# A change to a kernel

A Trainium2 kernel in raw Bass. Each change is traced through the code before it is run; then its result is given, and at the end why.

## The inputs

From the reference program:

~~~python
D_MODEL = 1024
BATCH = 1
SEQ = 512
DEPTH = 1
D_MIX = D_MODEL
ATTN_HEADS = 8
HEAD_DIM = 64
D_ATTN = ATTN_HEADS * HEAD_DIM
CONV_GROUPS = 8
D_CONV = D_MIX - D_ATTN
CONV_WIDTH = 3
IDX_HEADS = 8
IDX_DIM = 64
MAX_TOPK = 256
Q_BLOCK = 128
PEER_HEADS = 8
PEER_KEYS = 128
PEER_EXPERTS = PEER_KEYS * PEER_KEYS
PEER_HALF = 128
PEER_QDIM = 2 * PEER_HALF
PEER_TOPK = 16
EPS = 1e-6
SPLITS = [D_ATTN, D_ATTN, D_ATTN, D_CONV, D_CONV, D_CONV, IDX_HEADS * IDX_DIM, IDX_DIM, IDX_HEADS]
D_IN = sum(SPLITS)
CHUNK = 64
A_HEADS = 8
A_HEAD_DIM = 64
A_WIDTH = A_HEADS * A_HEAD_DIM
A_LEFT_CHUNKS = 8
A_BAND = (A_LEFT_CHUNKS + 1) * CHUNK
A_REL_CLIP = 256
A_N_REL = (CHUNK - 1) + A_REL_CLIP + 1
B_HEADS = 4
B_HEAD_DIM = 128
B_WIDTH = B_HEADS * B_HEAD_DIM
B_CONV = 4
C_WINDOWS = (2, 4, 8, 16)
C_GROUPS = 4
C_GROUP_DIM = 128
C_WIDTH = C_GROUPS * C_GROUP_DIM
N_BRANCH = 3
D_IN_2 = 3 * A_WIDTH + 4 * B_WIDTH + 2 * B_HEADS + C_WIDTH + N_BRANCH * D_MODEL
MOE_GROUPS = 4
def setup_inputs(seed=0):
    out = dict(first_inputs(seed))
    for name, value in second_inputs(seed + 1).items():
        if name != "x":
            out[name + "_2"] = value
    for name, value in third_inputs(seed + 2).items():
        if name != "x":
            out[name + "_3"] = value
    return out
def setup_inputs(seed=0):
    import zlib
    import numpy as np
    out = dict(_drawn_inputs(seed))
    spreads = {}
    factors = {'q_norm_w': 4.012,
     'k_norm_w': 4.426,
     'conv_b': 3.709,
     'gdn_dt_bias_2': 5.288,
     'norm_gain_3': 8.0,
     'w_in_3': 5.509,
     'b_forget_3': 8.0,
     'fox_qk_gain_3': 8.0,
     'moba_qk_gain_3': 8.0,
     'swa_qk_gain_3': 8.0,
     'sinks_3': 64.0,
     'w_out_3': 5.464,
     'rel_bias_3': 8.0}
    for name, (base, spread) in spreads.items():
        noise = np.random.default_rng([zlib.crc32(name.encode()), seed]).standard_normal(out[name].shape)
        drawn = base * np.exp(spread * noise) if base else spread * noise
        out[name] = __import__('jax').numpy.asarray(drawn.astype(out[name].dtype))
    for name, factor in factors.items():
        out[name] = (out[name] * factor).astype(out[name].dtype)
    return out
~~~

## The kernel

This version passes the check below. Parts that the changes do not touch are left out, as marked.

~~~python
import math
from contextlib import ExitStack
import numpy as np
import concourse.bass as bass
from concourse import mybir
ALU = mybir.AluOpType
ACT = mybir.ActivationFunctionType
AX = mybir.AxisListType.X
F32 = mybir.dt.float32
U32 = mybir.dt.uint32
I32 = mybir.dt.int32
F32R = mybir.dt.float32r
P = 128
L = 512
NT = L // P
D = 1024
KD = D // P
# ... lines 18 to 34 left out
    def sem(self, name):
        s = self.nc.alloc_semaphore(f"{self.tag}_{name}")
        self.sems.append(s)
        return s
# ... lines 39 to 45 left out
        self.eng, self.sem, self.n = eng, sem, 0
# ... lines 47 to 55 left out
def tile(t):
    return slice(t * P, (t + 1) * P)
# ... lines 58 to 80 left out
    return st.sb(name + "_high", shape, F32R), st.sb(name + "_low", shape, F32R)
HEADS, HD = 8, 64
DA = HEADS * HD
# ... lines 84 to 99 stand in the diff
        v = st.sb("v", [P, 2, PT])
        ix = st.sb("ix", [P, 2, PT], U32)
        ixf = st.sb("ixf", [P, 2, PT])
        combo = st.sb("combo", [P, PT * PT])
        ts = st.sb("ts", [P, 2, PT])
        pos = st.sb("pos", [P, PT], U32)
        part = st.sb("part", [P, 2, PT], U32)
        partf = st.sb("partf", [P, 2, PT])
        pick = st.sb("pick", [P, 2, PT, PT])
        ef = st.sb("ef", [P, 2, PT])
        shift = st.sb("shift", [P, 2, PT])
        z = st.sb("z", [P, 1])
        uv = st.sb("uv", [P, R, 2, D])
        act_in = st.sb("act_in", [P, 2, PT])
# ... lines 114 to 120 stand in the diff
        uv_in = [st.sem(f"uv_in{i}") for i in range(R)]
        dotted, gelued, softened, weighed = st.sem("dotted"), st.sem("gelued"), st.sem("softened"), st.sem("weighed")
# ... lines 123 to 140 stand in the diff
            def _(pool):
                for g in range(G):
                    pool.wait_ge(chosen, g + 1)
                    for n in range(g * PT, (g + 1) * PT):
                        side, i = of_head(n)
                        if n >= R:
                            pool.wait_ge(added, n - R + 1)
                        pool.indirect_dma_start(uv[:, n % R, :, :].rearrange("p a d -> p (a d)"), None, A["peer_uv"],
                                                bass.IndirectOffsetOnAxis(ap=experts[:, side, i:i + 1], axis=0))\
# ... lines 150 to 168 stand in the diff
                        mm = nc.tensor.matmul(banks[h % 4][:, tile(j)], pqT[:, 2 * h + j, tile(0)], skT[:, 2 * h + j, :],
                                              start=True, stop=True)
                    mm.then_inc(scored, 1)
                def later_scores(t):
                    for b in range(4):
                        pe.wait_ge(moved, b + 5 if t == 1 else PH + 4 * (t - 2) + b + 1)
                        for j in range(4):
                            mm = nc.tensor.matmul(banks[b][:, tile(j)], pqT[:, 4 * b + j, tile(t)],
                                                  skT[:, 4 * b + j, :], start=True, stop=True)
                        mm.then_inc(scored, 1)
                def add_row(n):
                    t, m = place(n)
                    pe.wait_ge(diagonal, n + 1)
                    pe.wait_ge(uv_in[n % R], 16 * (n // R + 1))
                    for j in range(2):
# ... lines 184 to 202 stand in the diff
                        later_scores(1)
                for t in range(1, NT):
                    if t >= 2:
# ... lines 206 to 211 left out
            def _(act):
                def scores(t):
                    if t >= 2:
                        act.wait_ge(used, PH * (t - 1))
                    for b in range(4):
                        act.wait_ge(scored, PH + 4 * (t - 1) + b + 1)
                        nc.scalar.activation(s[:, t % 2, 4 * b:4 * b + 4, :], banks[b][:, :]
                                             .rearrange("p (j k) -> p j k", j=4), ACT.Copy).then_inc(moved, 1)
                def exponentials(g):
# ... lines 221 to 264 stand in the diff
                    if h == 5 and 1 <= t < NT - 1:
                        scores(t + 1)
            @block.vector
            def _(dve):
# ... lines 269 to 284 left out
                def keys(g):
                    t, h = divmod(g, PH)
                    dve.wait_ge(moved, PH + 4 * (t - 1) + h // 2 + 1 if t else h + 1)
                    yield from top16([(s[:, t % 2, 2 * h + a, :], v[:, a, :], ix[:, a, :]) for a in range(2)])
                    chain.step(nc.vector.tensor_copy(ixf[:, :, :], ix[:, :, :]))
                    nc.vector.tensor_tensor(combo[:, :].rearrange("p (i j) -> p i j", i=PT),
                                            v[:, 0, :].unsqueeze(2).broadcast_to([P, PT, PT]),
                                            v[:, 1, :].unsqueeze(1).broadcast_to([P, PT, PT]),
# ... lines 293 to 301 left out
                    for a in range(2):
                        chain.step(nc.vector.tensor_tensor(
                            pick[:, a], partf[:, a, :].unsqueeze(2).broadcast_to([P, PT, PT]),
                            C["iota16"].unsqueeze(1).broadcast_to([P, PT, PT]), ALU.is_equal))
                        yield
                    chain.join()
                    for a in range(2):
                        chain.step(nc.vector.tensor_tensor(
                            pick[:, a], pick[:, a], ixf[:, a, :].unsqueeze(1).broadcast_to([P, PT, PT]), ALU.mult))
# ... lines 311 to 314 left out
                    chain(nc.vector.scalar_tensor_tensor(ef[:, 0], ef[:, 0], float(PK), ef[:, 1], ALU.mult, ALU.add))
# ... lines 316 to 323 left out
                def softmax(g):
                    dve.wait_ge(exped, g + 1)
                    chain(nc.vector.reduce_sum(z[:, 0:1], shift[:, g % 2, :], AX))
                    chain(nc.vector.reciprocal(z[:, :], z[:, :]))
                    nc.vector.tensor_scalar(weights[:, g % 2, :], shift[:, g % 2, :], z[:, 0:1], None, ALU.mult)\
# ... lines 329 to 336 stand in the diff
                def dot(n):
                    t, m = place(n)
                    side, i = of_head(n)
                    dve.wait_ge(uv_in[n % R], 16 * (n // R + 1))
                    nc.vector.tensor_tensor_reduce(uv[:, n % R, 0, :], uv[:, n % R, 0, :], h2[:, t, :], 1.0, 0.0,
                                                   ALU.mult, ALU.add, act_in[:, side, i:i + 1]).then_inc(dotted, 1)
                def collect(t):
                    dve.wait_ge(added, (t + 1) * E)
                    for j in range(2):
                        nc.vector.tensor_copy(out[:, t, j * BANK:(j + 1) * BANK], acc[t % 2][j][:, :])\
# ... lines 347 to 352 left out
                def finish(steps):
                    for _ in steps:
                        pass
                finish(keys(0))
                for g in range(G):
                    t, h = divmod(g, PH)
                    coming = keys(g + 1) if g + 1 < G else iter(())
                    for i in range(PT):
                        n = g * PT + i
# ... lines 362 to 369 stand in the diff
                    if h == 2 and t:
                        collect(t - 1)
                    if t == NT - 1 and 3 <= h < 3 + NT - 1:
                        if h == 3:
# ... lines 374 to 380 stand in the diff
                    chain.step(nc.vector.tensor_tensor(out[:, NT - 1, side], acc[(NT - 1) % 2][j][:, :], gate_row[:, side], ALU.mult))
                chain.join()
                chain(nc.vector.tensor_tensor(x[:, NT - 1, :], x[:, NT - 1, :], out[:, NT - 1, :], ALU.add))
def first_mixer(nc, A, C, x, gate2):
    W = A["w_in"]
    KB = 1024
    with Stage(nc, "firsts") as st:
        arena = Arena(nc, st, 175 * KB)
# ... lines 389 to 396 left out
        h2 = arena.at(0, "h2", [P, NT, D])
        mod = arena.at(16 * KB, "mod", [P, 4, D])
        RAW = 3
        raw = arena.at(32 * KB, "raw", [P, RAW, 1024])
# ... lines 401 to 405 left out
        h2T = arena.at(72 * KB, "h2T", [P, KD, L])
# ... lines 407 to 432 left out
        pieces, starts, ends, now = [], [], [], 0.0
# ... lines 434 to 445 left out
        big, mid, spare, side = ([st.ps(f"{n}{i}") for i in range(2)] for n in ("acc", "mid", "spare", "side"))
# ... lines 447 to 449 left out
        high_done, low_done, bank_done = st.sem("w_high"), st.sem("w_low"), st.sem("bank_done")
        part_used, out_done = st.sem("part_used"), st.sem("out_done")
# ... lines 452 to 460 left out
        def wait_used(eng, p):
# ... lines 462 to 466 left out
            else:
                eng.wait_ge(out_done, 4)
# ... lines 469 to 489 left out
        def loads(sp_queue):
            yield -500.0
            sp_queue.dma_start(c_col[:, :], A["c_col"]).then_inc(c_in, 16)
            for n in range(8):
# ... lines 494 to 496 left out
                if n == 0:
                    sp_queue.dma_start(norm_row[:, :], A["norm1_w"].broadcast_to([P, D])).then_inc(rows_in, 16)
                    sp_queue.dma_start(mod1[:, :, :], A["b_ada"][:, 0:2 * D].rearrange("o (a n) -> o a n", a=2)
                                       .broadcast_to([P, 2, D])).then_inc(rows_in, 16)
                if 1 <= n <= 4:
                    sp_queue.dma_start(x[:, n - 1, :], A["x"][tile(n - 1), :]).then_inc(x_in[n - 1], 16)
            sp_queue.dma_start(C["all"], A["consts"]).then_inc(consts_in, 16)
            yield -60.0
            for dst, name in ((cw[:, :, :], "conv_w_col"), (cb[:, :], "conv_b_col"), (cgain[:, :], "conv_norm_col"),
                              (again[:, :], "attn_norm_col"), (qk_gain[:, :], "qk_norm_cols")):
                sp_queue.dma_start(dst, A[name]).then_inc(small_in, 16)
            for i, r in enumerate((2, 4, 3, 5)):
                sp_queue.dma_start(mod[:, i, :], A["b_ada"][:, r * D:(r + 1) * D].broadcast_to([P, D])).then_inc(mod_in, 16)
            yield 20.0
            sp_queue.wait_ge(rows_normed, NT)
            sp_queue.dma_start(norm_row[:, :], A["norm2_w"].broadcast_to([P, D])).then_inc(norm2_in, 16)
        def ada_in(sp_queue):
            for q in range(8 * (N_ADA - 4)):
                yield ada_key(q - 2) + 1.0
                if q >= 2:
                    sp_queue.wait_ge(ada_used, q - 1)
                j, k = 4 + q // 8, q % 8
                sp_queue.dma_start(ada_raw[:, q % 2, :], A["w_ada"][tile(k), column(j)]).then_inc(ada2_in[q % 2], 16)
            yield ada_key(8 * (N_ADA - 4)) + 8.0
            sp_queue.wait_ge(ada_out, N_ADA)
            sp_queue.dma_start(gate2, mod[0:1, 3, :]).then_inc(gate2_out, 16)
        def ada_tensor(pe):
# ... lines 524 to 534 left out
            for j in range(4, N_ADA):
# ... lines 536 to 542 left out
                nc.tensor.matmul(side[j % 2][:, :], C["ones"], ada_acc(j), start=True, stop=True).then_inc(ada_done, 1)
# ... lines 544 to 637 left out
        def weights_in(sp_queue):
            for p, piece in enumerate(pieces):
                yield -90.0 if p < RAW else starts[p - RAW] + 0.3 if p < HALF1 else split_key(p - RAW) + 2.0
                if p >= RAW:
                    sp_queue.wait_ge(low_done, p - RAW + 1)
                dst = raw[:, p % RAW, 0:piece["kb"] * piece["w"]].rearrange("p (k n) -> p k n", k=piece["kb"])
                sp_queue.dma_start(dst, piece["src"].rearrange("(k p) n -> p k n", p=P)).then_inc(loaded[p % RAW], 16)
# ... lines 645 to 653 left out
        def rounded(act):
            for p, piece in enumerate(pieces):
# ... lines 656 to 669 left out
                nc.scalar.activation(parts_of(p)[0], raw[:, p % RAW, 0:size], ACT.Copy).then_inc(high_done, 1)
        def rests(dve):
            for p, piece in enumerate(pieces):
# ... lines 673 to 676 left out
                nc.vector.tensor_tensor(wl, raw[:, p % RAW, 0:size], wh.bitcast(F32), ALU.subtract).then_inc(low_done, 1)
        def products(pe):
            for p, piece in enumerate(pieces[:HALF1]):
                name, m = piece["group"]
                yield starts[p]
                pe.wait_ge(low_done, p + 1)
# ... lines 683 to 686 left out
                if name == "out":
# ... lines 688 to 693 left out
                    for t in range(NT):
# ... lines 695 to 702 left out
                        if m == 3:
                            mm.then_inc(out_done, 1)
# ... lines 705 to 717 left out
            for t in range(NT):
                yield starts[HALF1] + 5.6 * t
                if t == 0:
                    pe.wait_ge(y_rooted, NT)
                    pe.wait_ge(scaled, n_works)
                    pe.wait_ge(low_done, len(pieces))
# ... lines 724 to 732 left out
                mm.then_inc(out_done, 1)
# ... lines 734 to 738 left out
        use = {g: i for i, g in enumerate(users)}
# ... lines 740 to 901 left out
        at = done_key("k", 3) + 19.0
# ... lines 903 to 1105 left out
        def spare_vector(dve):
# ... lines 1107 to 1113 left out
            for key, _, what, i in sorted(later):
# ... lines 1115 to 1141 left out
                else:
                    dve.wait_ge(y_normed, i + 1)
                    for b in range(4):
                        dve.wait_ge(y_high, 4 * i + b + 1)
                        nc.vector.scalar_tensor_tensor(yT[1][:, b, tile(i)], yr[:, b, tile(i)], again[:, b:b + 1],
                                                       yT[0][:, b, tile(i)].bitcast(F32), ALU.mult, ALU.subtract)\
# ... lines 1148 to 1153 stand in the diff
            return ends[HALF1 - 1] - 4.2 + 1.4 * t + 0.2
        def half1_key(t):
            return starts[HALF1] + 5.6 * (t + 1)
        def closed_vector(dve):
# ... lines 1158 to 1162 left out
            for key, what, t in sorted(later):
                yield key
                if what < 2:
                    n = NT * what + t
                    part = slice(BANK * what, BANK * what + BANK)
                    dve.wait_ge(out_done, n + 1)
# ... lines 1169 to 1178 left out
                elif what == 3:
# ... lines 1180 to 1184 left out
                    nc.vector.tensor_tensor(h2[:, t, :], h2[:, t, :], mod[:, 2, :], ALU.add).then_inc(h2_ready, 1)
                else:
                    dve.wait_ge(h2_turned, t + 1)
                    nc.vector.tensor_copy(h2T[turned_part(NT - 1, 1)], four(half0_banks[t % 4])).then_inc(h2_last, 1)
        def closed_scalar(act):
# ... lines 1190 to 1195 left out
            for key, what, t in sorted(later):
# ... lines 1197 to 1208 left out
                else:
# ... lines 1210 to 1212 left out
                    nc.scalar.activation(h2T[turned_part(t, half)], four(half0_banks[n % 4]), ACT.Copy).then_inc(h2_moved, 1)
        def closed_tensor(pe):
            for n in range(2 * NT):
# ... lines 1216 to 1220 left out
                for b in range(4):
                    tr = nc.tensor.transpose(half0_banks[n % 4][:, tile(b)], h2[:, t, tile(4 * half + b)], C["ident"])
                tr.then_inc(h2_turned, 1)
        with nc.Block(no_gpsimd_drain=True) as block:
            @block.sync
# ... lines 1226 to 1231 stand in the diff
                      closed_tensor(pe))
            @block.scalar
            def _(act):
                weave(rows_scalar(act), rounded(act), emptied_by_scalar(act), conv_scalar(act), spare_scalar(act),
                      rel_scalar(act), soft_scalar(act), closed_scalar(act))
            @block.vector
            def _(dve):
                weave(ada_vector(dve), rows_vector(dve), rests(dve), conv_vector(dve), spare_vector(dve), rel_vector(dve),
# ... lines 1240 to 1257 stand in the diff
BW = BH * BD
WINDOWS = (2, 4, 8, 16)
PADW = max(WINDOWS)
GROUPS, PER_GROUP = 4, 8
NE = GROUPS * PER_GROUP
FF = 512
# ... lines 1264 to 1292 left out
    at = np.clip(distances(), -(CH - 1), A_CLIP) + CH - 1
# ... lines 1294 to 1307 left out
        A[n] = row(I[n + "_2"])
# ... lines 1309 to 1314 left out
        self.nc, self.tag, self.base = nc, st.tag, -(-nc.sbuf_base // 32) * 32
        st.sb("arena", [P, size // 4])
    def at(self, offset, name, shape, dt=F32):
        return self.nc.alloc_sbuf_tensor_at(f"{self.tag}_{name}", list(shape), dt, offset=self.base + offset)
# ... lines 1319 to 1334 left out
def mixers(nc, A, C, x):
    W = A["w_in_2"]
    KB = 1024
    with Stage(nc, "mixers") as st:
# ... lines 1339 to 1345 left out
        arena = Arena(nc, st, 175 * KB)
        xT = (arena.at(0, "xT_high", [P, KD, L], F32R), arena.at(16 * KB, "xT_low", [P, KD, L], F32R))
        yT_parts = (arena.at(0, "yT_high", [P, KD, L], F32R), arena.at(16 * KB, "yT_low", [P, KD, L], F32R))
        RAW = 3
        raw = arena.at(32 * KB, "raw", [P, RAW, 1024])
        high, low = (arena.at((44 + 8 * i) * KB, n, [P, 2, 1024], F32R) for i, n in enumerate(("high", "low")))
        at, qkv = 60 * KB, []
# ... lines 1353 to 1360 left out
        k_tm, v_tm, qkT, wT, uu, dec, Lm, QK, T, TT, Lx0, Lx1, kb, vb, S = work.values()
# ... lines 1362 to 1370 left out
        gate = {2: arena.at(late, "gate2", [P, KD, L]), 0: arena.at(late + 24 * KB, "gate0", [P, KD, L]),
# ... lines 1372 to 1386 left out
        pieces, starts, now = [], [], 0.0
# ... lines 1388 to 1429 left out
        high_done, low_done, bank_done = st.sem("w_high"), st.sem("w_low"), st.sem("bank_done")
# ... lines 1431 to 1433 left out
        gated = {n: st.sem(f"gate{n}_ready") for n in (0, 1, 2)}
# ... lines 1435 to 1443 left out
        part_used, out_done, closed = st.sem("part_used"), st.sem("out_done"), st.sem("closed")
# ... lines 1445 to 1463 left out
        def wait_used(eng, p):
# ... lines 1465 to 1469 left out
            else:
                eng.wait_ge(out_done, 4 * (i // 4) + 4)
        def wait_multiplied(eng, name, m):
            eng.wait_ge(bank_done, number[name, m] + 1)
        def weights_in(sp):
            for p, piece in enumerate(pieces):
                yield -100.0 if p < RAW else starts[max(0, p - RAW - 1)] + 0.3
                if p >= RAW:
                    sp.wait_ge(low_done, p - RAW + 1)
                dst = raw[:, p % RAW, 0:piece["kb"] * piece["w"]].rearrange("p (k n) -> p k n", k=piece["kb"])
                sp.dma_start(dst, piece["src"].rearrange("(k p) n -> p k n", p=P)).then_inc(loaded[p % RAW], 16)
        def products(pe):
            ready = {"o2": (pooled_low, 4), "o0": (band_low, 4), "o1": (delta_low, BH)}
            for p, piece in enumerate(pieces):
# ... lines 1484 to 1486 left out
                pe.wait_ge(low_done, p + 1)
# ... lines 1488 to 1490 left out
                for i, (name, m) in enumerate(piece["groups"]):
                    n = number[name, m]
                    if name == "out":
                        half, kp = divmod(m, 4)
                        pe.wait_ge(y_low, 2 * kp + 2)
                        for t in range(NT):
# ... lines 1497 to 1502 left out
                            if kp == 3:
                                mm.then_inc(out_done, 1)
# ... lines 1505 to 1537 left out
        def rounded(act):
            for p, piece in enumerate(pieces):
# ... lines 1540 to 1544 left out
                nc.scalar.activation(high[:, p % 2, 0:size], raw[:, p % RAW, 0:size], ACT.Copy).then_inc(high_done, 1)
        def rests(dve):
            for p, piece in enumerate(pieces):
# ... lines 1548 to 1550 left out
                nc.vector.tensor_tensor(low[:, p % 2, 0:size], raw[:, p % RAW, 0:size],
                                        high[:, p % 2, 0:size].bitcast(F32), ALU.subtract).then_inc(low_done, 1)
# ... lines 1553 to 1589 left out
        def gates_opened(act):
            for i in (2, 0, 1):
# ... lines 1592 to 1595 left out
                for part in range(2):
                    yield group_key[number[f"gate{i}", 4 * part + 3]] + 0.15
                    wait_emptied(act, f"gate{i}", 4 * part + 3)
# ... lines 1599 to 1636 left out
        def rows_closed(dve):
            for n in range(2 * NT):
                half, t = divmod(n, NT)
                yield group_key[number["out", 4 * half + 3]] - 4.0 + 1.5 * t
                dve.wait_ge(out_done, n + 1)
# ... lines 1642 to 1988 left out
        PE_STEPS, LV = 18, len(LEVELS) - 1
# ... lines 1990 to 2082 left out
        def delta_scalar(act, s):
            d, hs = stream_sems[s], slice(SH * s, SH * s + SH)
# ... lines 2085 to 2087 left out
            for t in range(NT):
                base = PE_STEPS * t
                yield hop(s, t, 1)
                act.wait_ge(d["pe"], base + 1)
# ... lines 2092 to 2094 left out
                act.wait_ge(d["pe"], base + 2)
# ... lines 2096 to 2100 left out
                act.wait_ge(d["pe"], base + 3)
                nc.scalar.activation(qkT[:, hs, :], half_bank(two), ACT.Copy).then_inc(d["qkT"], 1)
                for j in range(LV):
                    yield hop(s, t, 10 + 4 * j)
                    act.wait_ge(d["pe"], base + 4 + 2 * j)
                    nc.scalar.activation(X[:, hs, :], half_bank(two), ACT.Copy).then_inc(d["x"], 1)
                yield hop(s, t, 30)
                act.wait_ge(d["pe"], base + 14)
                nc.scalar.activation(wT[:, hs, :], half_bank(two), ACT.Copy).then_inc(d["wT"], 1)
                for c in range(2):
                    half = slice(CH * c, CH * c + CH)
                    yield hop(s, t, 34 + 4 * c)
                    act.wait_ge(d["pe"], base + 16 + 2 * c)
# ... lines 2114 to 2126 left out
        def delta_vector(dve, s):
            d, heads, hs = stream_sems[s], range(SH * s, SH * s + SH), slice(SH * s, SH * s + SH)
# ... lines 2129 to 2138 left out
            for t in range(NT):
                base = PE_STEPS * t
# ... lines 2141 to 2165 left out
                dve.wait_ge(d["pe"], base + 3)
# ... lines 2167 to 2181 left out
                for j in range(LV):
                    yield hop(s, t, 12 + 4 * j)
                    dve.wait_ge(d["pe"], base + 5 + 2 * j)
# ... lines 2185 to 2197 left out
                dve.wait_ge(d["pe"], base + 14)
                nc.vector.tensor_copy(uu[:, hs, :], half_bank(one)).then_inc(d["uu"], 1)
                dve.wait_ge(d["uu"], t + 1)
                for c in range(2):
                    half = slice(CH * c, CH * c + CH)
                    yield hop(s, t, 32 + 4 * c)
                    dve.wait_ge(d["pe"], base + 15 + 2 * c)
# ... lines 2205 to 2210 left out
                    dve.wait_ge(d["pe"], base + 16 + 2 * c)
# ... lines 2212 to 2267 left out
def routing(nc, A, C, x, st, f, rows):
    NL = GROUPS + NE
    raw, xg, ob, banks, wts, over, rows_in, rows_out, w_slot = (f[n] for n in ("raw", "xg", "ob", "banks", "wts", "over", "rows_in",
# ... lines 2271 to 2273 left out
    w_raw, w_high, w_low = st.sb("w_raw", [P, KD, NL]), st.sb("rw_high", [P, KD, NL], F32R), st.sb("rw_low", [P, KD, NL], F32R)
# ... lines 2275 to 2279 left out
    hits, before, pos, count = (st.sb(n, s) for n, s in (("hits", [P, NT, NE]), ("before", [P, NT, NE]), ("pos", [P, NT, NE]),
                                                         ("count", [P, NE])))
    at, most, facts = st.sb("at", [P, 2, NT]), st.sb("most", [P, 1]), st.sb("facts", [P, 2, NT, 4])
    filled, at_slot = (b.rearrange("p (c n) -> p c n", c=2 * NT) for b in (ob[:, 0, :], squares[:, :]))
    rows_loaded, router_loaded, last_loaded, x_stored, slots_made = (
        st.sem(n) for n in ("rows_loaded", "router_loaded", "last_loaded", "x_stored", "slots_made"))
    meaned, mean_ready, varied, rooted, x_ready, turned, x_high, x_low = (
        st.sem(n) for n in ("r_meaned", "r_mean_ready", "r_varied", "r_rooted", "r_x_ready", "r_turned", "r_x_high", "r_x_low"))
    eps_set, w_rounded, w_rest, routed, copied, lg_turned, cleared = (
        st.sem(n) for n in ("eps_set", "rw_rounded", "rw_rest", "routed", "routed_copied", "lg_turned", "xg_zeroed"))
# ... lines 2290 to 2356 left out
    def router_scalar(act):
        yield 9.5
        act.wait_ge(router_loaded, 32)
        nc.scalar.activation(w_high[:, :, :], w_raw[:, :, :], ACT.Copy).then_inc(w_rounded, 1)
# ... lines 2361 to 2390 left out
    def router_vector(dve):
# ... lines 2392 to 2399 left out
        nc.vector.tensor_tensor(w_low[:, :, :], w_raw[:, :, :], w_high[:, :, :].bitcast(F32), ALU.subtract).then_inc(w_rest, 1)
# ... lines 2401 to 2479 left out
    with nc.Block(no_gpsimd_drain=True) as block:
        @block.sync
        def _(sp):
            sp.dma_start(ob[:, 0, :], A["ln1_g"].broadcast_to([P, D])).then_inc(rows_loaded, 16)
            sp.dma_start(ob[:, 1, :], A["ln1_b"].broadcast_to([P, D])).then_inc(rows_loaded, 16)
            sp.dma_start(w_raw[:, :, :], A["router_w"].rearrange("(k p) n -> p k n", p=P)).then_inc(router_loaded, 16)
# ... lines 2486 to 2513 left out
def slotted_experts(nc, A, C, x, wts, over, rows):
    FB, HP, RAW, RING, XG = FF // P, KD // 2, 6, 3, 4
# ... lines 2516 to 2518 left out
    pieces = []
# ... lines 2520 to 2530 left out
    with Stage(nc, "slotted") as st:
        rows_in, rows_out, w_slot = st.sb("rows_in", [P, NE], U32), st.sb("rows_out", [P, NE], U32), st.sb("w_slot", [P, NE])
        raw = st.sb("raw", [P, RAW, HP * FF])
# ... lines 2534 to 2544 left out
        high_done, low_done, used = st.sem("w_high"), st.sem("w_low"), st.sem("w_used")
# ... lines 2546 to 2555 left out
        routing(nc, A, C, x, st, dict(raw=raw, xg=xg, ob=ob, high=high, low=low, wts=wts, over=over, rows_in=rows_in,
                                      rows_out=rows_out, w_slot=w_slot, x_rows=x_rows, results=results, scattered=scattered,
                                      weights_in=weights_in, RAW=RAW, act_h=act_h, banks=(*ps_x, *ps_h, ps_t, *ps_o, spare_bank)), rows)
        with nc.Block(no_gpsimd_drain=True) as block:
            @block.sync
            def _(sp):
                for p in range(RAW, len(pieces)):
                    sp.wait_ge(low_done, p - RAW + 1)
# ... lines 2564 to 2857 left out
GH = GW // HD
# ... lines 2859 to 2880 left out
WIN_AT = [P * t * (t + 1) // 2 for t in range(NT)]
ROWS_AT = 163 * 1024
def last_rows(nc):
    base = -(-nc.sbuf_base // 32) * 32
    return nc.alloc_sbuf_tensor_at("last_rows", [P, 3, D], F32, offset=base + ROWS_AT)
def third_block(nc, A, C, x, out, results, rows):
    W = A["w_in_3"]
    KB = 1024
    with Stage(nc, "third") as st:
        arena = Arena(nc, st, 175 * KB)
# ... lines 2891 to 2898 left out
        RAW = 3
        raw = arena.at(32 * KB, "raw", [P, RAW, 1024])
# ... lines 2901 to 2906 left out
        bias, gate = arena.at(132 * KB, "bias", [P, GH, WIN_AT[-1] + L]), arena.at(132 * KB, "gate", [P, KD, L])
        probs = arena.at(152 * KB, "probs", [P, 2, L])
        squares = arena.at(152 * KB, "squares", [P, D])
        lg, sp = arena.at(156 * KB, "lg", [P, 2, L]), arena.at(160 * KB, "sp", [P, 2, L])
# ... lines 2911 to 2930 left out
        pieces, starts, ends, now = [], [], [], 0.0
# ... lines 2932 to 2943 left out
        big, mid, spare, sb_bank = ([st.ps(f"{n}{i}") for i in range(2)] for n in ("acc", "mid", "spare", "stick"))
        out_banks = (*sb_bank, *mid, *spare, *big)
        loaded = [st.sem(f"w_loaded{i}") for i in range(RAW)]
        high_done, low_done, bank_done = st.sem("w_high"), st.sem("w_low"), st.sem("bank_done")
        part_used, out_done, closed, stored = st.sem("part_used"), st.sem("out_done"), st.sem("closed"), st.sem("stored")
# ... lines 2949 to 3138 left out
        use = {g: i for i, g in enumerate(users)}
# ... lines 3140 to 3215 left out
        at = done_key("ff", 0) + 23.0
# ... lines 3217 to 3649 left out
    I = {k: np.asarray(v) for k, v in I.items()}
    A = {"consts": np.concatenate(list(CONSTS.values()), axis=1)}
# ... lines 3652 to 3671 left out
def program(nc, A, out, blocks=(1, 2, 3)):
# ... lines 3673 to 3676 left out
        C = {name: consts[:, a:a + w] for name, (a, w) in CONST_AT.items()}
# ... lines 3678 to 3686 left out
def columns(v):
# ... lines 3688 to 3696 left out
    A = {n: nc.dram_tensor("in_" + n, a.shape, mybir.dt.from_np(a.dtype), kind="ExternalInput").ap()
         for n, a in arrays.items()}
# ... lines 3699 to 3702 left out
~~~

## The check

Each version is built for the chip and then run in the instruction-level simulator with its race detector on. The run must end, and the outputs must be finite and agree with the reference within bounds. A version can fail by a data race, a semaphore race, a deadlock, NaN or inf, wrong values, a read of memory that it has not written, or a refusal by the build. The simulator fills memory that was never written with NaN and refuses most reads of bytes that still belong to an earlier tile.

## Change 1, to the kernel above

~~~diff
--- before.py
+++ after.py
@@ -84,16 +84,19 @@
 TOPK = 128
 PH, PK, PT = 8, 128, 16
 TAKEN = -3e38
-def retrieval(nc, A, C, arena, h2, h2T, out, x, gate):
+def retrieval(nc, A, C, arena, h2, h2T, out, x, gate, w_first, skT):
     E, R, G, FEW = PH * PT, 10, NT * PH, 4
     N = G * PT
-    KB, NQ, AHEAD = 1024, 2 * PH, 10
-    pqT, skT = arena.at(16 * KB, "pqT", [P, NQ, L]), arena.at(48 * KB, "skT", [P, NQ, PK])
+    KB, NQ, AHEAD = 1024, 2 * PH, 6
+    pqT = arena.at(16 * KB, "pqT", [P, NQ, L])
     s = arena.at(56 * KB, "s", [P, 2, NQ, PK])
     gate_row = arena.at(16 * KB, "gate_row", [P, D])
     w_raw = arena.at(64 * KB, "w_raw", [P, 2, KD, P])
-    woven = {0: (10,), 1: (11,), 2: (12,), 3: (13,), 4: (14, 15)}
-    scores_after = {1: 5, 3: 6, 4: 7}
+    woven = {h: (AHEAD + 2 * h, AHEAD + 2 * h + 1) for h in range((NQ - AHEAD) // 2)}
+    scores_after = {h: AHEAD // 2 + h for h in woven}
+    firsts = [q * FEW for q in range(N // FEW - 1)] + [N - 4, N - 2, N - 1]
+    group_of = {n: q for q, n in enumerate(firsts)}
+    counts = [b - a for a, b in zip(firsts, firsts[1:] + [N])]
     with Stage(nc, "peer") as st:
         experts = st.sb("experts", [P, 2, PT], U32)
         weights = st.sb("weights", [P, 2, PT])
@@ -114,7 +117,8 @@
         diag = st.sb("diag", [P, 4, P])
         banks = [st.ps(f"s{i}") for i in range(4)]
         acc = [[st.ps(f"acc{i}{j}") for j in range(2)] for i in range(2)]
-        w_in, sk_in, multiplied, q_moved = [st.sem(f"wq_in{i}") for i in range(2)], st.sem("sk_in"), st.sem("multiplied"), st.sem("q_moved")
+        w_in, multiplied, q_moved = [st.sem(f"wq_in{i}") for i in range(4)], st.sem("multiplied"), st.sem("q_moved")
+        near_done, near_moved = st.sem("near_done"), st.sem("near_moved")
         scored, moved = st.sem("scored"), st.sem("scores_moved")
         shifted, exped, used, done = st.sem("shifted"), st.sem("exponentials"), st.sem("scores_used"), st.sem("chain")
         chosen = st.sem("experts_chosen")
@@ -123,18 +127,22 @@
         diagonal, added, stored, gate_in = st.sem("diagonal"), st.sem("added"), st.sem("stored"), st.sem("gate_in")
         def place(n):
             return n // E, n % E
+        def place_of(m):
+            return m % 4 if m < 12 else 2 + m % 2
+        def query_weights(m):
+            return w_raw[:, m % 2] if place_of(m) >= 2 else w_first[m % 2]
         def of_head(n):
             return n // PT % 2, n % PT
         with nc.Block(no_gpsimd_drain=True) as block:
             @block.sync
             def _(sp):
-                for m in range(NQ):
-                    if m >= 2:
+                for m in range(2, NQ):
+                    if m >= 12:
                         sp.wait_ge(multiplied, m - 1)
-                    sp.dma_start(w_raw[:, m % 2], A["peer_wq"][:, tile(m)].rearrange("(k p) n -> p k n", p=P))\
-                        .then_inc(w_in[m % 2], 16)
-                    if m == 1:
-                        sp.dma_start(skT[:, :, :], A["subkeys_T"]).then_inc(sk_in, 16)
+                    elif m >= 4:
+                        sp.wait_ge(multiplied, m - 3)
+                    sp.dma_start(query_weights(m), A["peer_wq"][:, tile(m)].rearrange("(k p) n -> p k n", p=P))\
+                        .then_inc(w_in[place_of(m)], 16)
                 sp.wait_ge(scored, PH + 4 * (NT - 1))
                 sp.dma_start(gate_row[:, :], gate.broadcast_to([P, D])).then_inc(gate_in, 16)
             @block.gpsimd
@@ -150,19 +158,26 @@
                             .then_inc(uv_in[n % R], 16)
             @block.tensor
             def _(pe):
+                def near_product(m):
+                    for k in range(KD):
+                        mm = nc.tensor.matmul(acc[1][m][:, 0:P], w_first[m][:, k, :], h2T[:, k, 0:P], start=(k == 0),
+                                              stop=(k == KD - 1))
+                    mm.then_inc(near_done, 1)
                 def product(m, k):
-                    if k == 0:
-                        pe.wait_ge(w_in[m % 2], 16 * (m // 2 + 1))
-                        if m >= 2:
-                            pe.wait_ge(q_moved, m - 1)
-                    mm = nc.tensor.matmul(acc[1][m % 2][:, :], w_raw[:, m % 2, k, :], h2T[:, k, :], start=(k == 0),
-                                          stop=(k == KD - 1))
+                    columns = slice(P, L) if m < 2 else slice(0, L)
+                    if k == 0 and m >= 2:
+                        rounds = sum(place_of(i) == place_of(m) for i in range(2, m + 1))
+                        pe.wait_ge(w_in[place_of(m)], 16 * rounds)
+                        pe.wait_ge(q_moved, m - 1)
+                    mm = nc.tensor.matmul(acc[1][m % 2][:, columns], query_weights(m)[:, k, :], h2T[:, k, columns],
+                                          start=(k == 0), stop=(k == KD - 1))
                     if k == KD - 1:
                         mm.then_inc(multiplied, 1)
                 def first_scores(h):
-                    pe.wait_ge(q_moved, 2 * h + 2)
                     if h == 0:
-                        pe.wait_ge(sk_in, 16)
+                        pe.wait_ge(near_moved, 2)
+                    else:
+                        pe.wait_ge(q_moved, 2 * h + 2)
                     if h >= 4:
                         pe.wait_ge(moved, h - 3)
                     for j in range(2):
@@ -184,19 +199,20 @@
                         mm = nc.tensor.matmul(acc[t % 2][j][:, :], diag[:, n % 4, :], uv[:, n % R, 1, j * BANK:(j + 1) * BANK],
                                               start=(m == 0), stop=(m == E - 1))
                     mm.then_inc(added, 1)
+                near_product(0)
+                near_product(1)
                 for m in range(AHEAD):
                     for k in range(KD):
                         product(m, k)
-                    if m >= 2 and m % 2 == 0:
-                        first_scores(m // 2 - 1)
-                first_scores(AHEAD // 2 - 1)
+                    if m == 0:
+                        first_scores(0)
+                    if m >= 3 and m % 2 == 1:
+                        first_scores(m // 2)
                 for h in range(PH):
-                    steps = [(m, k) for m in woven.get(h, ()) for k in range(KD)]
-                    per = len(steps) // KD
                     for i in range(PT):
                         add_row(h * PT + i)
-                        for step in steps[i * per:(i + 1) * per]:
-                            product(*step)
+                        if h in woven:
+                            product(woven[h][i // KD], i % KD)
                     if h in scores_after:
                         first_scores(scores_after[h])
                     if h == 5:
@@ -221,44 +237,50 @@
                     act.wait_ge(shifted, g + 1)
                     nc.scalar.activation(shift[:, g % 2, :], shift[:, g % 2, :], ACT.Exp).then_inc(exped, 1)
                 def gelu(q):
-                    side, i = of_head(q * FEW)
-                    act.wait_ge(dotted, (q + 1) * FEW)
-                    nc.scalar.activation(act_in[:, side, i:i + FEW], act_in[:, side, i:i + FEW], ACT.Gelu_apprx_tanh)\
+                    side, i = of_head(firsts[q])
+                    few = slice(i, i + counts[q])
+                    act.wait_ge(dotted, firsts[q] + counts[q])
+                    nc.scalar.activation(act_in[:, side, few], act_in[:, side, few], ACT.Gelu_apprx_tanh)\
                       .then_inc(gelued, 1)
                 def diagonals(q):
                     act.wait_ge(weighed, q + 1)
-                    for n in range(q * FEW, (q + 1) * FEW):
+                    for n in range(firsts[q], firsts[q] + counts[q]):
                         side, i = of_head(n)
                         if n >= 4:
                             act.wait_ge(added, n - 3)
                         nc.scalar.activation(diag[:, n % 4, :], C["ident"], ACT.Copy, scale=weights[:, side, i:i + 1])\
                           .then_inc(diagonal, 1)
+                def near_copied(m):
+                    act.wait_ge(near_done, m + 1)
+                    nc.scalar.activation(pqT[:, m, 0:P], acc[1][m][:, 0:P], ACT.Copy).then_inc(near_moved, 1)
                 def query_moved(m):
+                    columns = slice(P, L) if m < 2 else slice(0, L)
                     act.wait_ge(multiplied, m + 1)
-                    nc.scalar.activation(pqT[:, m, :], acc[1][m % 2][:, :], ACT.Copy).then_inc(q_moved, 1)
+                    nc.scalar.activation(pqT[:, m, columns], acc[1][m % 2][:, columns], ACT.Copy).then_inc(q_moved, 1)
                 def first_scores(h):
                     act.wait_ge(scored, h + 1)
                     nc.scalar.activation(s[:, 0, 2 * h:2 * h + 2, :], banks[h % 4][:, 0:2 * PK].rearrange("p (j k) -> p j k", j=2),
                                          ACT.Copy).then_inc(moved, 1)
+                near_copied(0)
+                near_copied(1)
+                first_scores(0)
                 for m in range(AHEAD):
                     query_moved(m)
                     if m >= 3 and m % 2 == 1:
-                        first_scores(m // 2 - 1)
-                    if m == 4:
+                        first_scores(m // 2)
+                    if m == 3:
                         exponentials(0)
-                first_scores(AHEAD // 2 - 1)
                 for g in range(G):
                     t, h = divmod(g, PH)
-                    for i in range(PT // FEW):
-                        q = g * (PT // FEW) + i
+                    mine = [q for q, n in enumerate(firsts) if n // PT == g]
+                    for i, q in enumerate(mine):
                         gelu(q)
                         diagonals(q)
                         if i == 2 and g + 1 < G:
                             exponentials(g + 1)
-                        if i == 2 and g < PH:
-                            for m in woven.get(g, ()):
-                                query_moved(m)
-                    if g < PH and g in scores_after:
+                        if i >= 2 and g in woven:
+                            query_moved(woven[g][i - 2])
+                    if g in scores_after:
                         first_scores(scores_after[g])
                     if g == 5:
                         scores(1)
@@ -329,8 +351,8 @@
                       .then_inc(softened, 1)
                     dve.wait_ge(softened, g + 1)
                 def weigh(q):
-                    side, i = of_head(q * FEW)
-                    few = slice(i, i + FEW)
+                    side, i = of_head(firsts[q])
+                    few = slice(i, i + counts[q])
                     dve.wait_ge(gelued, q + 1)
                     nc.vector.tensor_tensor(weights[:, side, few], weights[:, side, few], act_in[:, side, few],
                                             ALU.mult).then_inc(weighed, 1)
@@ -362,8 +384,8 @@
                         dot(n)
                         if i == 1:
                             softmax(g)
-                        if n >= FEW and i % FEW == 0:
-                            weigh(n // FEW - 1)
+                        if n and n in group_of:
+                            weigh(group_of[n] - 1)
                         for _ in range(3):
                             next(coming, None)
                     finish(coming)
@@ -374,7 +396,7 @@
                             dve.wait_ge(gate_in, 16)
                             dve.wait_ge(stored, 2 * (NT - 1))
                         finish(opened(h - 3))
-                weigh(N // FEW - 1)
+                weigh(len(firsts) - 1)
                 dve.wait_ge(added, N)
                 for j in range(2):
                     side = slice(j * BANK, (j + 1) * BANK)
@@ -1148,6 +1170,7 @@
                           .then_inc(y_low, 1)
         gated, closed, half_squared, whole, rooted2, h2_ready = (st.sem(n) for n in ("gated", "closed", "half_squared", "whole",
                                                                                      "rooted2", "h2_ready"))
+        query_in, subkeys = st.sem("query_in"), arena.at(48 * KB, "subkeys", [P, 2 * PH, PK])
         h2_chain, h2_turned, h2_moved, h2_last = (st.sem(n) for n in ("h2_chain", "h2_turned", "h2_moved", "h2_last"))
         og = temp
         def half0_key(t):
@@ -1226,6 +1249,13 @@
             def _(sp_queue):
                 weave(loads(sp_queue), weights_in(sp_queue), ada_in(sp_queue))
                 sp_queue.wait_ge(gate2_out, 16)
+                sp_queue.wait_ge(low_done, len(pieces))
+                for m in range(2):
+                    sp_queue.dma_start(raw[:, m, :].rearrange("p (k n) -> p k n", k=KD),
+                                       A["peer_wq"][:, tile(m)].rearrange("(k p) n -> p k n", p=P)).then_inc(query_in, 16)
+                sp_queue.wait_ge(out_done, 4)
+                sp_queue.dma_start(subkeys[:, :, :], A["subkeys_T"]).then_inc(query_in, 16)
+                sp_queue.wait_ge(query_in, 48)
             @block.tensor
             def _(pe):
                 weave(ada_tensor(pe), rows_tensor(pe), products(pe), spare_tensor(pe), rel_tensor(pe), soft_tensor(pe),
@@ -1240,18 +1270,19 @@
                       soft_vector(dve), closed_vector(dve))
                 dve.wait_ge(h2_moved, 2 * NT - 1)
                 dve.wait_ge(h2_last, 1)
-        return arena.base, h2, h2T
+        early = [raw[:, m, :].rearrange("p (k n) -> p k n", k=KD) for m in range(2)]
+        return arena.base, h2, h2T, early, subkeys
 def first_block(nc, A, C, x):
     KB = 1024
     with Stage(nc, "first") as blk:
         gate2 = nc.dram_tensor("gate2_row", (1, D), F32, kind="Internal").ap()
-        base, h2, h2T = first_mixer(nc, A, C, x, gate2)
+        base, h2, h2T, early, subkeys = first_mixer(nc, A, C, x, gate2)
         clear_spent_semaphores(nc)
         with Stage(nc, "ffn") as ffn:
             arena = Arena(nc, ffn, 88 * KB)
             assert arena.base == base
             out = arena.at(72 * KB, "out", [P, NT, D])
-            retrieval(nc, A, C, arena, h2, h2T, out, x, gate2)
+            retrieval(nc, A, C, arena, h2, h2T, out, x, gate2, early, subkeys)
 CH = 64
 A_CLIP = 256
 BH, BD = 4, 128
~~~

### Trace

1. Hunks in order.
- Head: `AHEAD` 10→6; `skT` becomes the argument `subkeys`; `woven` = {0:(6,7), 1:(8,9), 2:(10,11), 3:(12,13), 4:(14,15)}; `scores_after` = {0:3, 1:4, 2:5, 3:6, 4:7}; `firsts`, `counts`.
- Semaphores: four `w_in`, `near_done`, `near_moved`; `sk_in` removed.
- Sync loads: m = 2..15 into `w_raw` or `w_first`.
- PE: `near_product` into `acc[1][m][:, 0:P]`; `product` writes `P:L` for m<2; new order.
- ACT: `near_copied`, `query_moved` over `columns`, new order, groups by `firsts`.
- DVE: `weigh` by `firsts`.
- `first_mixer`: two weight loads into `raw[:, 0:2]`, `subkeys` at 48 KB, `query_in`.

2. Weight slots. `place_of` for m=2..11 gives 2,3,0,1,2,3,0,1,2,3, and for 12..15 gives 2,3,2,3. Places 0 and 1 are `w_first` (32–40 KB); places 2 and 3 are `w_raw` (64–72 KB). Is a slot reloaded under its reader? m=4 overwrites `w_first[0]` after `multiplied >= 1`, the end of product 0. `near_product(0)` precedes it on PE, and the Trainium skill (TensorE: Matmul & The Clock Gate) states that matmuls complete in program order. m=11 waits 8, which is product 7, the last user of place 3. m=12 waits 11, product 10 on place 2; m=15 waits 14, product 13. `rounds`: m=4 gives 16 on `w_in[0]`, m=8 gives 32, m=14 gives 64 on `w_in[2]` (2,6,10,12,14 is five loads). Recounted: m=12 gives 64 and m=14 gives 80, each equal to the loads issued so far. Every load follows the consumption of the one before it on that semaphore.

3. Overlap of `pqT` (16–48 KB) and `w_first`. Each m is 512×4 = 2 KB, so `pqT[:, m]` starts at 16+2m KB. m=8,9 cover 32–36 KB (`w_first[0]`); m=10,11 cover 36–40 KB (`w_first[1]`). The last reader of `w_first[0]` is product 8, and `query_moved(8)` waits `multiplied >= 9`. The last reader of `w_first[1]` is product 9, and `query_moved(10)` waits 11. The last loads (m=8, 9) are waited for by those products. `place_of` keeps m≥12 off these bytes, so no `raw` read follows a `pqT` write.

4. `w_raw` at 64–72 KB aliases `s[:, 1]`. `scores(1)` writes it after `scored >= 9`, which comes from `later_scores(1)` at h==5, behind product 15 (h=4) on PE. Ordered.

5. Early loads. The `raw` slots are overwritten after `low_done >= len(pieces)`. The last DVE read is the incrementing instruction, and it reads `wh`, the result of ACT's read of `raw`. `subkeys` covers 48–56 KB (16×128×4 = 8 KB) after `out_done >= 4`. What lives there in `first_mixer` is in lines left out. `wait_ge(query_in, 48)` counts all three DMAs on the queue before the block ends; this replaces the removed `sk_in` wait and the first two `w_in` waits. Both tensors are read later under the names that wrote them.

6. Bank `acc[1][0]` at the start. PE issues `near_product(0)` (columns 0:128, `near_done`=1), `near_product(1)`, then `product(0, k)`. The waits there stand under `if k == 0 and m >= 2:`, so m=0 and m=1 issue with none. `product(0, 0)` writes `acc[1][0][:, 128:512]`. ACT runs `near_copied(0)`: `act.wait_ge(near_done, m + 1)`, then reads `acc[1][0][:, 0:P]`. Does anything hold product 0 behind that read? The only PE wait on `near_moved` is in `first_scores(0)`, issued at `if m == 0:` after all eight matmuls of product 0. In the other direction, ACT's first wait on `multiplied` comes in `query_moved(0)`, after both near copies. So eight PE writes and one ACT read of `acc[1][0]` are unordered. Both cover 128 partitions, all four quadrants. The columns are disjoint, and `start=True` clears only bits, so the near data survives. But the Trainium skill (PSUM — Partial Sum Buffer) states that a TensorE write and a ScalarE read on one bank × quadrant collide even at disjoint columns. That presumes `acc[1][0]` is a single bank: a matmul output of 512 fp32 columns filled it whole before the change, which is one bank. This is a PSUM bank conflict.

7. Bank `acc[1][1]`. Product 1 is issued after `first_scores(0)` and its `wait_ge(near_moved, 2)`, so both near reads are finished. Product 2 waits `q_moved >= 1`, the copy of product 0; product 15 waits 14, the copy of product 13. These close.

8. Scores. `first_scores(0)` reads `pqT[:, 0:2, 0:128]`, written by the near copies. PE at m=3 runs `first_scores(1)` with `q_moved >= 4`; ACT does `query_moved(3)` after `multiplied >= 4`, then waits `scored >= 2`. m=5 needs 6. `exponentials(0)` after m=3 needs only `moved >= 1`. Product 5 waits `q_moved >= 4`, already given; `first_scores(2)` needs `query_moved(5)`, which ACT reaches after the exponential. `scored` and `moved` still count 8 in order of h.

9. Woven trips, g=0. PE: rows 0–7 with product 6, rows 8–15 with product 7, `first_scores(3)` at `q_moved >= 8`. ACT at i=2: `diagonals(2)` waits `added` up to 8, then `exponentials(1)`, then `query_moved(6)` needs `multiplied >= 7`, raised after `add_row(7)`. At i=3: `weigh(3)` sits at DVE n=16, after `finish(keys(1))`, which needs `moved >= 2`; then `query_moved(7)`, `first_scores(3)`. In trip g, DVE needs `moved >= g+2`, and ACT holds g+3 on entry for g≤4. In g=2, product 11 waits `q_moved >= 10`, given in g=1. In g=3, load 12 needs product 10 and load 13 product 11, both from h=2; load 14 needs product 12. No cycle forms. `later_scores(1)` waits `moved` 5..8, reached by g=4.

10. Groups. N=512, `firsts` = 0,4,…,504,508,510,511: 130 groups, with counts ending 4,2,1,1. In g=31 `mine` has six groups, 31 is not in `woven`, and i==2 is cut by `g + 1 < G`. DVE weighs group 127 at n=510 and 128 at n=511, then 129 after the loop. `gelu(129)` waits `dotted >= 512`. Slices 12:14, 14:15, 15:16 stay inside `PT`. `diag[:, n % 4]` keeps `added >= n - 3`. The counts agree.

11. Weighing. The unordered PE write and ACT read of bank `acc[1][0]` exist on every schedule and come at the very start of `retrieval`; no printed line closes them. Steps 2–4 and 7–10 close. The 48 KB load rests on unseen lines. The one doubt is whether the detector treats disjoint columns of one bank as a conflict. The forecast is a data race of the PSUM bank kind.

Verdict before the run: it fails with a data race (chance of passing: 17 in 100).

### Result

The version failed with a data race.

~~~text
PsumBankConflict: PSUM bank conflict (core 0): Activation READ(peer_acc10) and the earlier PE WRITE(peer_acc10) both use PSUM bank 6, partitions 0-31, and nothing orders them: the earlier instruction is PE instruction #1337 and engine Activation is only synchronized with PE instructions through #1328.
Prior Instruction I-5792 :  PE Matmult out=[dt.float32@peer_acc10_set+128:[[512, 128], [1, 384]]] in=[dt.float32@firsts_h2T_66_set+128:[[4096, 128], [1, 384]], dt.float32@firsts_raw_57_set:[[3072, 128], [1, 128]]] start_tensor_calc=True stop_tensor_calc=False tile_size=(128, 128) tile_position=(0, 0) 
Current Instruction I-8089 : ACT Activation wait:S[peer_near_done]>=1 out=[dt.float32@ffn_pqT_3667_set:[[8192, 128], [1, 128]]] in=[dt.float32@peer_acc10_set:[[512, 128], [1, 128]], 0, 1, 0] func=ActivationFunctionType.Copy  update:S[peer_near_moved]++1
~~~

## Trying a fix

Step 6 found this fault: the message's PE WRITE is `product(0, 0)` on columns 128:512 of `acc[1][0]`, the Activation READ is `near_copied(0)`, both in bank 6. PE must wait for that copy; a `near_moved` wait supplies it.

~~~diff
--- before.py
+++ after.py
@@ -166,4 +166,6 @@
                 def product(m, k):
                     columns = slice(P, L) if m < 2 else slice(0, L)
+                    if k == 0 and m < 2:
+                        pe.wait_ge(near_moved, m + 1)
                     if k == 0 and m >= 2:
                         rounds = sum(place_of(i) == place_of(m) for i in range(2, m + 1))
~~~

Product 0 now starts after `near_moved >= 1`, so the copy has left its bank; product 1 repeats the count 2 that `first_scores(0)` already demands. No cycle forms: both near products precede the wait on PE, and the near copies wait only on `near_done`. The second increment follows the first on ACT. The remaining risk is the 48 KB load of `subkeys`, whose earlier tenants are in left-out lines. Chance of passing: 85 in 100.

The patched version passed the check.

The run confirms that product 0 waiting for the near copy closes the conflict and the check found no second fault behind it; the patched version was not run on a chip. This cures the fault but gives up product 0's overlap with that copy. Product 1's wait repeats one already made. "PE must wait for that copy" is too strong: a near product in the then idle `acc[0][0]` would need no wait there.

## Why change 1 failed

The rule is from the Trainium skill (PSUM — Partial Sum Buffer): two engines on one bank × quadrant at the same time collide even at disjoint columns. Before the change, products 0 and 1 also skipped the `q_moved` wait, safely, since nothing in this block read those banks earlier.

A chip would be harmed whenever the two accesses overlap in time: that page gives `PSUM_COLLISION`, status 1004 and wrong data for the reader (not run).

The trace in hindsight. Step 6 decided it. One number was false: step 2's "m=14 gives 64"; five loads give 80, as the same step corrected. Step 5 rested on left-out lines for what occupies 48–56 KB, and step 8's "needs only `moved >= 1`" rested on the unprinted path to `shifted`. The message settles step 11's doubt: disjoint columns of one bank count as a conflict. The patched version keeps the early loads, the aliasing of `pqT` with `w_first` and the regrouping, so the simulator accepts them together.

To carry over. When a PSUM product is split into column ranges so that one part can be copied out early, check that the next matmul into that bank × quadrant waits for the copy, or goes to another bank or quadrant. Disjoint columns of one bank × quadrant do not separate the accesses of two engines, be they reads or writes.
